# A change to a kernel

A Trainium2 kernel in Tile. Each change is traced through the code before it is run; then its result is given, and at the end why.

## The inputs

From the reference program:

~~~python
D_MODEL = 1024
BATCH = 1
SEQ = 1024
DEPTH = 2
GRID_W = 64
CTX_LEN = 256
MLA_HEADS = 8
MLA_NOPE = 64
MLA_ROPE = 32
MLA_V = 64
MLA_QK = MLA_NOPE + MLA_ROPE
MLA_WIDTH = MLA_HEADS * MLA_V
Q_RANK = 256
KV_RANK = 128
SC_WIDTH = 256
SC_K = 3
CF_WIDTH = 256
CF_K = 31
D_MIX = MLA_WIDTH + SC_WIDTH + CF_WIDTH
IN_SPLITS = (Q_RANK, KV_RANK, MLA_ROPE, MLA_WIDTH, SC_WIDTH, SC_WIDTH, SC_WIDTH, SC_WIDTH, 2 * CF_WIDTH, CF_WIDTH)
D_IN = Q_RANK + KV_RANK + MLA_ROPE + MLA_WIDTH + 4 * SC_WIDTH + 3 * CF_WIDTH
ROPE_THETA = 10000.0
Q_BLOCK = 128
EPS = 1e-6
LN_EPS = 1e-5
DEPTH_2 = 1
N_BRANCH = 3
BRANCH_WIDTH = 512
SSM_HEADS = 8
SSM_HEAD_DIM = 64
SSM_INNER = 512
SSM_GROUPS = 2
SSM_STATE = 128
SSM_CONV = 4
SSD_CHUNK = 128
SSM_XBC = SSM_INNER + 2 * SSM_GROUPS * SSM_STATE
SB_HEADS = 4
SB_HEAD_DIM = 128
SB_INNER = 512
SB_BLOCK = 128
GDN_HEADS = 4
GDN_HEAD_DIM = 128
GDN_INNER = 512
GDN_CONV = 4
GDN_CHUNK = 64
MOE_GROUPS = 4
EXPERTS_PER_GROUP = 8
N_EXPERTS = 32
def setup_inputs(seed=0):
    out = dict(first_inputs(seed))
    for name, value in second_inputs(seed + 1).items():
        if name != "x":
            out[name + "_2"] = value
    return out
def setup_inputs(seed=0):
    import zlib
    import numpy as np
    out = dict(_drawn_inputs(seed))
    spreads = {}
    factors = {'ctx': 4.997,
     'q_norm_w': 8.0,
     'kv_norm_w': 8.0,
     'q_head_norm_w': 8.0,
     'k_head_norm_w': 8.0,
     'cf_conv_b': 7.451,
     'cf_ln_w': 8.0,
     'cf_ln_b': 8.0,
     'cf_pw_b': 7.261,
     'b_ada_2': 3.131,
     'norm_mix_2': 8.0,
     'norm_ffn_2': 6.846,
     'ssm_conv_b_2': 33.77,
     'ssm_d_2': 64.0,
     'ssm_norm_2': 8.0,
     'sb_q_norm_2': 8.0,
     'sb_k_norm_2': 8.0,
     'gdn_a_log_2': 2.676,
     'gdn_norm_2': 8.0,
     'b_group_2': 25.211,
     'b_router_2': 8.0}
    for name, (base, spread) in spreads.items():
        noise = np.random.default_rng([zlib.crc32(name.encode()), seed]).standard_normal(out[name].shape)
        drawn = base * np.exp(spread * noise) if base else spread * noise
        out[name] = jnp.asarray(drawn.astype(out[name].dtype))
    for name, factor in factors.items():
        out[name] = (out[name] * factor).astype(out[name].dtype)
    return out
~~~

## The kernel

This version passes the check below. Parts that the changes do not touch are left out, as marked.

~~~python
import itertools
import math
from contextlib import ExitStack
import concourse.bass as bass
import concourse.tile as tile
from concourse import mybir
from concourse.masks import make_identity
F32 = mybir.dt.float32
F32R = mybir.dt.float32r
BF = mybir.dt.bfloat16
I32 = mybir.dt.int32
AF = mybir.ActivationFunctionType
# ... lines 13 to 15 left out
D = 1024
T = 1024
TC = 256
NT = D // 128
# ... lines 20 to 26 left out
PS1 = {"a": 4, "b": 3, "m": 1}
STATIC = 2
AHEAD2 = 3
# ... lines 30 to 42 stand in the diff
QK = 96
def f32(ap):
    return ap.bitcast(F32)
class Act:
    def __init__(self, k, name, nf, nt, dt=F32, pad=0, alt=False):
        self.alt = alt
# ... lines 49 to 52 left out
        self.slots = {}
# ... lines 54 to 61 left out
    def ap(self, f, t0=0, n=None):
# ... lines 63 to 65 left out
    def __init__(self, k, name, nf, nt, alt=False):
        self.hi = Act(k, name + "_hi", nf, nt, F32R, alt=alt)
        self.lo = Act(k, name + "_lo", nf, nt, F32R, alt=alt)
    def ap(self, f, t0=0, n=None):
# ... lines 70 to 79 left out
class Queue:
    def __init__(self):
        self.gens, self.credit = [], 0.0
    def add(self, gen):
        self.gens.append(gen)
    def step(self, rate=1.0):
        self.credit += rate
        while self.credit >= 1 and self.gens:
            self.credit -= 1
            try:
                if next(self.gens[0]) is False:
                    self.credit = 0.0
                    return
            except StopIteration:
                self.gens.pop(0)
        if not self.gens:
            self.credit = 0.0
    def drain(self):
        while self.gens:
            self.step()
class Ahead:
    def __init__(self, gen, n):
        self.gen, self.n = iter(gen), n
        self.done = []
    def more(self):
        self.done.extend(itertools.islice(self.gen, 1))
    def take(self):
        while len(self.done) <= self.n:
            n = len(self.done)
            self.more()
            if len(self.done) == n:
                break
        return self.done.pop(0)
class Kernel:
    def __init__(self, tc, ins, out):
        self.tc, self.nc, self.ins, self.out = tc, tc.nc, ins, out
        self.uid = 0
        self.bg, self.nq, self.late, self.pq = Queue(), Queue(), Queue(), Queue()
        self.ahead = 0
    def slot(self, name, dt=F32, alt=False):
        self.uid += 1
        pool = self.alt if alt and self.alt else self.big
        return pool.tile([128, SL], dt, name=f"{name}_{self.uid}", tag="s")
    def alt_pool(self, n):
        es = ExitStack()
        self.alt = es.enter_context(self.tc.tile_pool(name="alt", bufs=n, reuse_waits="tile"))
# ... lines 126 to 130 left out
    def mixer_pool(self):
        es = ExitStack()
        self.mpool = self.phase_pool = es.enter_context(
            self.tc.tile_pool(name="mixers", bufs=1, reuse_waits="tile"))
        return es
    def tmp(self, name, dt=F32, g="t", n=512):
        self.uid += 1
        pool = self.mpool if g in "msr" else self.phase_pool if g == "g" else self.tpool
        return pool.tile([128, n], dt, name=f"{name}_{self.uid}", tag=g, bufs=TBUFS[g])
# ... lines 140 to 142 left out
    def ps(self, name, g="a"):
        self.uid += 1
        return self.psum.tile([128, 512], F32, name=f"{name}_{self.uid}", tag=g, bufs=self.pbufs[g])
# ... lines 146 to 148 left out
        self.psum = es.enter_context(self.tc.tile_pool(name="ps" + "".join(bufs), bufs=1, space=PSUM, reuse_waits="tile"))
        return es
    def const(self, shape, name, dt=F32, tag=None, keep=False):
        pool = self.cpool if keep or not self.phase_pool else self.phase_pool
        return pool.tile(shape, dt, name=name, tag=tag or name, bufs=1)
    def split(self, hi, lo, src, scale=None, lo_eng=None):
# ... lines 155 to 161 left out
    def mm3(self, ps, pairs):
        nc = self.nc
        n = len(pairs)
# ... lines 165 to 177 stand in the diff
        self.split(hi[:, :a * m], lo[:, :a * m], raw[:, :a * m], lo_eng=eng)
        return view(hi), view(lo)
    def rsqrt(self, out, src, scale, eps):
        nc = self.nc
        nc.scalar.activation(out, src, AF.Sqrt, bias=eps[:out.shape[0]], scale=scale)
        nc.vector.reciprocal(out, out)
    def exp_ln(self):
        self.tc.keep_in_program_order(self.nc.scalar.preload_act_table_set("natural_log_exp_and_others"))
    def rsqrt_el(self, out, src, scale, eps):
        nc = self.nc
        nc.scalar.activation(out, src, AF.Ln, bias=eps[:out.shape[0]], scale=scale)
# ... lines 189 to 191 left out
        nc.scalar.activation(out, src, AF.Exp, scale=-1.0)
# ... lines 193 to 196 left out
        self.ident = self.const([128, 128], "ident")
        make_identity(nc, self.ident)
        self.ones = self.const([128, 128], "ones")
        nc.gpsimd.memset(self.ones, 1.0)
        self.eps = self.const([128, 1], "eps")
# ... lines 202 to 204 left out
    def vectors(self):
        nc, ins = self.nc, self.ins
        rows = []
        def add(name, ap, r, w=128):
            rows.append((name, ap, r, w))
        def v(name, l=None):
            a = ins[name]
            a = a if l is None else a[l]
            if len(a.shape) == 2:
                a = a.rearrange("k f -> (k f)")
            n = a.shape[0]
            return a.rearrange("(a p) -> a p", p=128), n // 128
        for nm in ("c", "c_2"):
            a, r = v(nm, 0)
# ... lines 219 to 230 stand in the diff
                   "sb_q_norm_2", "sb_k_norm_2", "gdn_conv_w_2", "gdn_norm_2"):
            a, r = v(nm, 0)
            add(nm, a, r)
        self.vcol = {}
        n = 0
        tiles = []
        cur, used = [], 0
        for name, ap, r, w in rows:
            if name is None or used + r > 128:
                tiles.append((cur, used))
# ... lines 241 to 243 left out
            cur.append((name, ap, r, w, used))
            used += r
        tiles.append((cur, used))
        total = sum(u for _, u in tiles)
        self.vt = self.const([128, total], "vt", keep=True)
        base = 0
        loaded = []
        for i, (cur, used) in enumerate(tiles):
            t = self.tmp("vrow", g="t" if i else "b")
# ... lines 253 to 259 stand in the diff
        for i, (t, used, base) in enumerate(loaded):
            p = self.ps("vps")
            nc.tensor.transpose(p[:, :used], t[:used, :128], self.ident[:used, :used])
# ... lines 263 to 265 left out
    def vec(self, name, i=None):
        c, r = self.vcol[name]
        return self.vt[:, c:c + r] if i is None else self.vt[:, c + i:c + i + 1]
    def cond(self, cols):
        nc = self.nc
        t = self.const([128, NT, 32], "cact" + cols[0])
        nc.vector.memset(t, 0.0)
        for i, nm in enumerate(cols):
            nc.scalar.activation(t[:, :, i:i + 1], self.vec(nm).rearrange("p (a o) -> p a o", o=1), AF.Silu)
        return t
    def mod_tile(self, name, r, m):
        return self.const([128, r, m], "mod" + name, keep=name == "2")
    def modulation(self, mod, w, bias, cact, m, groups, ahead=0):
        nc = self.nc
# ... lines 280 to 286 stand in the diff
                raws.append(rv)
            return raws
        loads = Ahead(map(load, [(chunks, kt) for chunks in groups for kt in range(0, NT, 2)]), ahead)
        for _ in range(ahead):
            loads.more()
        if ahead:
            yield
        for chunks in groups:
            p = self.ps("mps", "m")
            ng = len(chunks)
            for kt in range(0, NT, 2):
                raws = loads.take()
                for a in range(2):
                    for g in range(ng):
                        nc.tensor.matmul(p[32 * g:32 * g + 32], cact[:, kt + a, :], raws[g][:, a, :],
                                         start=(kt + a == 0), stop=(kt + a == NT - 1))
                yield
            rows = 32 * ng
            s = self.tmp("ms", g="b")
            nc.vector.tensor_copy(s[:rows], p[:rows])
            q = self.ps("mq", "m")
            for i in range(4):
                nc.tensor.transpose(q[:, i * 128:i * 128 + rows], s[:rows, i * 128:(i + 1) * 128],
                                    self.ident[:rows, :rows])
            bc, _ = self.vcol[bias]
            for g, j in enumerate(chunks):
                src = q.rearrange("p (i g c) -> p i g c", i=4, g=4)[:, :, g, :m]
                b = self.vt[:, bc + 4 * j:bc + 4 * j + 4].rearrange("p (r o) -> p r o", o=1).to_broadcast([128, 4, m])
                nc.vector.tensor_tensor(mod[:, 4 * j:4 * j + 4, :], src, b, op=ALU.add)
            yield
    def scale_shift(self, name, mod, i, norm, s0, b0):
        nc = self.nc
        t = self.const([128, 2, NT], "ss" + name, keep=name[0] == "2")
        nc.vector.scalar_tensor_tensor(t[:, 0, :], mod[:, s0:s0 + NT, i], 1.0, norm, op0=ALU.add, op1=ALU.mult)
        nc.vector.tensor_copy(t[:, 1, :], mod[:, b0:b0 + NT, i])
        return t
    def enter(self, S, X, src, t0, n):
# ... lines 324 to 348 stand in the diff
        if f == 0:
            S.acc = self.tmp("acc", g="n")
            nc.scalar.activation(S.acc[:, :n], x, AF.Square)
        else:
            sq = self.tmp("sq", g="b")
            nc.scalar.activation(sq[:, :n], x, AF.Square)
            nc.vector.tensor_add(S.acc[:, :n], S.acc[:, :n], sq[:, :n])
    def norm_sum(self, S, t0, n):
        nc = self.nc
        p = self.ps("np", "b")
        r = S.rs[t0]
        nc.tensor.matmul(p[:, :n], self.ones, r[:, :n], start=True, stop=True)
        self.rsqrt(r[:, :n], p[:, :n], 1.0 / D, self.eps)
# ... lines 362 to 371 left out
    def col_tiles(self, w, groups, streams, lead=0, late=0, ahead=0):
        wv = w.rearrange("(a p) f -> p a f", p=128)
        chunks = [(h, t0, min(512, nt - t0), ev) for h, nt, ev in streams for t0 in range(0, nt, 512)]
        def one(g, W, h, t0, n, ev):
            for c0 in g:
                p = self.ps("pj")
                wh, wl = W[c0]
# ... lines 379 to 381 left out
        W = {}
        first = [c0 for g in groups[:lead] for c0 in g]
# ... lines 384 to 404 left out
    def mixer_evac(self, l, nt, S):
        nc = self.nc
        S.z = Act(self, "z", 2, nt, pad=15)
        S.sc = Act(self, "sc", 2, nt, pad=1)
# ... lines 409 to 414 left out
        held = {}
        S.gates = set()
        def evac(c0, t0, n, p):
            def gate(f, func):
# ... lines 419 to 453 left out
    def mixer_conv(self, l, nt, S):
        nc, ins = self.nc, self.ins
        n0 = min(512, nt)
        acc = Act(self, "ca", 2, nt)
# ... lines 458 to 475 left out
        for t0 in range(0, nt, 512):
# ... lines 477 to 482 left out
            for i in range(2):
                a = acc.ap(i, t0, n)
                nc.vector.scalar_tensor_tensor(a, p[:, :n], -1.0 / 256, a, op0=ALU.mult, op1=ALU.add)
                sq = self.tmp("sq", g="b")
# ... lines 487 to 510 left out
    def short_conv(self, l, nt, S):
# ... lines 512 to 514 left out
        acc = Act(self, "cb", 2, nt)
# ... lines 516 to 533 left out
    def low_rank(self, l, h, nt, W, S):
        nc = self.nc
        S.cq = Split(self, "cq", 2, nt)
        S.ckv = Split(self, "ckv", 1, nt)
        S.kr = self.const([128, nt // 128, 32], f"kr{l}_{nt}", tag=f"kr{nt}")
        S.krss = self.const([128, nt // 128], f"krss{l}_{nt}", tag=f"krss{nt}")
        for t0 in range(0, nt, 512):
            n = min(512, nt - t0)
            nb = n // 128
            ss = self.small("ss", 8)
            raws = []
            for b in range(nb):
# ... lines 546 to 549 left out
                raw = self.tmp("lraw")
# ... lines 551 to 559 left out
            self.rsqrt(ss[:, :2 * nb], ss[:, :2 * nb], 1.0 / 256, self.eps)
            pt = [self.ps("lt", "b") for _ in range(3)]
            for b in range(nb):
                raw = raws[b]
                nc.vector.tensor_scalar(raw[:, :256], raw[:, :256], ss[:, 2 * b:2 * b + 1], None, op0=ALU.mult)
                nc.vector.tensor_scalar(raw[:, 256:384], raw[:, 256:384], ss[:, 2 * b + 1:2 * b + 2], None, op0=ALU.mult)
                for i in range(3):
                    nc.tensor.transpose(pt[i][:, b * 128:(b + 1) * 128], raw[:, i * 128:(i + 1) * 128], self.ident)
            for i in range(2):
                self.split(S.cq.hi.ap(i, t0, n), S.cq.lo.ap(i, t0, n), pt[i][:, :n], self.vec(f"q_norm_w{l}", i))
            self.split(S.ckv.hi.ap(0, t0, n), S.ckv.lo.ap(0, t0, n), pt[2][:, :n], self.vec(f"kv_norm_w{l}", 0))
            yield
    def rope_tables(self, l, which):
# ... lines 573 to 579 stand in the diff
            o = slice(16 * h, 16 * h + 16)
            x = slice(16 - 16 * h, 32 - 16 * h)
            nc.vector.tensor_tensor(t[:, :, 0, o], cs[:, :, 0, :], w[:, None, o].to_broadcast([128, 8, 16]), op=ALU.mult)
# ... lines 583 to 585 left out
    def rope_apply(self, x, nh, tab, tb, eng):
        w, t = tab
        if tb is None:
            eng.tensor_tensor(x, x, w[:, None, :].to_broadcast([128, nh, 32]), op=ALU.mult)
# ... lines 590 to 597 left out
        eng.tensor_tensor(x, x, sv, op=ALU.add)
    def up_weights(self, l):
        ins = self.ins
# ... lines 601 to 604 left out
    def make_q(self, l, t0, nt, W, S, rope):
        nc = self.nc
        wq, _ = W
        nb = min(512, nt - t0) // 128
        qs = []
        ss = self.small("ssq", 32)
# ... lines 611 to 632 left out
    def make_kv(self, l, nt, W, S, rope):
        nc = self.nc
        wk = W[1]
        S.v = []
        for t0 in range(0, nt, 512):
            nb = min(512, nt - t0) // 128
            ss = self.small("ssk", 32)
# ... lines 640 to 662 left out
            for b in range(nb):
# ... lines 664 to 666 left out
                eng = nc.gpsimd if b % 2 else nc.vector
# ... lines 668 to 673 left out
    def prep_k(self, l, pair, Sx, Sc, K):
        nc = self.nc
        sc = self.hw["k", l]
        rows = []
# ... lines 678 to 710 left out
    def prep_q(self, l, pair, S, t0, nb, K, nw, Q):
# ... lines 712 to 738 left out
        nc.tensor.transpose(pm[:2 * nb, :128], mx[:, :2 * nb], self.ident)
# ... lines 740 to 746 left out
    def attend(self, l, pair, t0, n, Q, K, nkb, vrows, S):
        nc = self.nc
# ... lines 749 to 754 stand in the diff
                e = pt[:, j * 512:j * 512 + n]
# ... lines 756 to 764 stand in the diff
            for j in range(2):
                s = self.ps("st")
                self.mm3(s[:, :n], [(K.blocks[j][kb], (hi[:97, j * n:(j + 1) * n], lo[:97, j * n:(j + 1) * n]))])
# ... lines 768 to 772 left out
            last = kb, pt
        values(*last)
        Q.po, Q.acc = po, acc
    def attend_end(self, l, pair, t0, n, Q, S):
        nc = self.nc
        po, acc = Q.po, Q.acc
# ... lines 779 to 788 left out
    def attention(self, l, Sx, Sc, queries):
# ... lines 790 to 805 left out
        for S in queries:
# ... lines 807 to 810 left out
        def ahead(i, n):
# ... lines 812 to 816 left out
        while 0 not in ready:
# ... lines 818 to 821 left out
        self.pq.drain()
        self.late.drain()
        self.bg.drain()
        yield
        end = None
        for i, (pair, S, t0, n) in enumerate(steps):
# ... lines 828 to 843 left out
        self.mods.drain()
        yield from self.attend_end(*end)
    def mixer_out(self, l, chunks, after):
# ... lines 847 to 874 left out
        for i, (S, nt, t0, xscr, scr_out, gate) in enumerate(chunks):
# ... lines 876 to 880 left out
            for o in range(NT):
                wh, wl = Ws.take()
# ... lines 883 to 905 left out
    def run(self, gen, rate=0.0, late=0.0):
        for _ in gen:
            if rate:
                self.bg.step(rate)
            if late:
                self.late.step(late)
    def first_block(self):
        nc, ins, tc = self.nc, self.ins, self.tc
# ... lines 914 to 928 left out
        vg = self.vectors()
        next(vg)
        ca = self.cond(["c", "c_ctx"])
        mods = [self.mod_tile("0", 24, 2), self.mod_tile("1", 24, 2)]
        ss = {}
        def scales(l):
            for i, nm in ((0, "x"), (1, "c")):
                ss[nm, l] = self.scale_shift(f"{nm}{l}", mods[l], i, self.vec(f"norm_w{l}"), 8, 0)
        xT, cT = Chunks(self, "xT", T, Act), Chunks(self, "cT", TC, Act)
        hx, hc = Chunks(self, "hx", T, Split), Chunks(self, "hc", TC, Split)
        def start(S, X, h, src, t0, n, scr, nm):
            yield from self.enter(S, X, src, t0, n)
            yield from self.norm_apply(h, X, S.rs[t0], t0, n, ss[nm, 0])
            for f in range(NT):
                nc.sync.dma_start(scr[f, :, t0:t0 + n], X.ap(f, t0, n))
# ... lines 944 to 978 stand in the diff
            Sc, Sx = L[l]
            ev, groups = self.mixer_evac(l, T, Sx)
            streams = [(hx, T, ev)]
            if not last:
                evc, _ = self.mixer_evac(l, TC, Sc)
                streams.append((hc, TC, evc))
            tiles = self.col_tiles(ins["w_in"][l], groups, streams, lead=2, late=LATE[l], ahead=LATE_AHEAD[l])
            nz = 8 if last else 12
# ... lines 987 to 992 stand in the diff
                    self.bg.add(conv(l, nt, S))
            self.mods = Queue()
            self.mods.add(self.modulation2() if last else rest_of_mods())
            for _ in tiles:
                self.bg.step(BG_RATE[l][0])
            WL = self.low_rank_weights(l)
            for S, h, nt in ((Sx, hx, T), (Sc, hc, TC)):
                self.run(self.low_rank(l, h, nt, WL, S), BG_RATE[l][1])
            for wh in ("q", "k"):
                self.rtab[wh, l] = self.rope_tables(l, wh)
            WU = self.up_weights(l)
            self.run(self.make_q(l, 0, T, WU, Sx, True), BG_RATE[l][1], LATE_RATE[l][0])
# ... lines 1005 to 1014 left out
            def norm(S, t0, n, last=last, box=box, Sx=Sx):
                nm, nt = ("x", T) if S is Sx else ("c", TC)
# ... lines 1017 to 1021 left out
            self.attention_done = lambda: self.run(att)
            for late in att:
                if late:
                    next(out)
            self.run(out)
            hx, hc = box["x"], box.get("c")
        while len(self.nq.gens) > 1:
            self.nq.step()
        self.xs = xs[2]
        return hx
    def modulation2(self):
        ca = self.cond(["c_2"])
# ... lines 1034 to 1040 stand in the diff
        nc = self.nc
        t = self.const([128, 128], name) if dt == F32 else self.tmp(name, g="b")[:, :128]
        nc.gpsimd.memset(t, yes)
# ... lines 1044 to 1047 left out
        r = self.const([128, 128], name + "r", dt)
        nc.vector.tensor_copy(r, t)
        return r
    def row_const(self, t, src):
        self.nc.gpsimd.dma_start(t, bass.AP(tensor=src.tensor, offset=src.offset,
                                            ap=[[0, 128], [1, src.shape[-1]]]))
    def consts2(self):
        nc, ins = self.nc, self.ins
# ... lines 1056 to 1075 left out
        for o, nm in ((0, "ssm_dt_bias_2"), (8, "gdn_dt_bias_2"), (12, "ssm_a_log_2"), (20, "gdn_a_log_2")):
# ... lines 1077 to 1085 left out
    def small_cols(self, h):
        nc = self.nc
        w = self.ins["w_in_2"][0].rearrange("(a p) f -> p a f", p=128)
        raw = self.slot("sw")
# ... lines 1090 to 1098 left out
        for t0 in (0, 512):
# ... lines 1100 to 1103 left out
            q = self.ps("sq")
# ... lines 1105 to 1147 left out
    def proj2(self, h):
        nc, ins = self.nc, self.ins
# ... lines 1150 to 1187 left out
        tiles = self.col_tiles(w, [(c,) for c in order], [(h, T, lambda c0, *a: evs[c0](c0, *a))], lead=1)
# ... lines 1189 to 1191 left out
        self.nq.drain()
        yield
        for i, _ in enumerate(tiles):
# ... lines 1195 to 1205 left out
        yield from self.col_tiles(w, [(c,) for c in order], [(h, T, lambda c0, *a: evs[c0](c0, *a))], lead=0)
# ... lines 1207 to 1213 left out
        yield from self.col_tiles(w, [(c,) for c in order], [(h, T, lambda c0, *a: evs[c0](c0, *a))], lead=0)
# ... lines 1215 to 1230 left out
    def sb_v(self, h):
        nc = self.nc
        wv = self.ins["w_in_2"][0].rearrange("(a p) f -> p a f", p=128)
        W = [self.weight("sbw", wv[:, 2 * i:2 * i + 2, 2568:3080]) for i in range(4)]
# ... lines 1235 to 1242 left out
    def sb_tile(self, part, hd):
        nc = self.nc
        def ev(c0, t0, n, p):
            r = self.tmp("sbr")
            nc.scalar.copy(r[:, :n], p)
            sq = self.tmp("sbq", g="b")
# ... lines 1249 to 1257 left out
    def sb_head(self, hd):
        nc = self.nc
        rows = []
# ... lines 1261 to 1277 left out
        for half in (0, 1):
            q0 = 512 * half
            po = self.ps("sbo", "d")
            R = self.tmp("sbR", g="s")
# ... lines 1282 to 1328 left out
    def mamba(self):
        nc = self.nc
        S = self.const([128, 8, 64], "mstate")
        nc.vector.memset(S, 0.0)
        for c in range(8):
# ... lines 1334 to 1405 left out
            sq = self.tmp("msq", g="m")
# ... lines 1407 to 1420 left out
    def gdn(self):
# ... lines 1422 to 1428 left out
        for c in range(8):
# ... lines 1430 to 1434 left out
            for i in range(2):
# ... lines 1436 to 1442 left out
                sq = self.tmp("gsq", g="m")
# ... lines 1444 to 1475 left out
        B, X, XT, W = (self.slot("gB" + str(i)) for i in range(4))
# ... lines 1477 to 1505 left out
        S = C([128, 512], "gstate")
        nc.vector.memset(S, 0.0)
        yield
        for c in range(8):
# ... lines 1510 to 1518 left out
            P, Q = PQ[0][c % 2][:, 0:512], PQ[0][c % 2][:, 512:1024]
# ... lines 1520 to 1548 left out
            for lv in range(2):
# ... lines 1550 to 1554 left out
                W = self.tmp("gW", g="m")
# ... lines 1556 to 1562 left out
                if lv == 0:
# ... lines 1564 to 1568 left out
                    Q = Q2
                P = P2
                yield
            kb = self.tmp("gkb", g="m")
# ... lines 1573 to 1598 left out
            sq = self.tmp("gsq", g="m")
# ... lines 1600 to 1609 left out
    def branches(self):
# ... lines 1611 to 1637 left out
        for _ in load(0):
# ... lines 1639 to 1642 left out
        for i, b, o, q, t0 in steps:
            if (o, q, t0) == (0, 0, 0):
                nxt.drain()
# ... lines 1646 to 1649 left out
            if q == 0 and t0 == 0:
                wh, wl = Ws.take()
# ... lines 1652 to 1669 left out
        nc, ins = self.nc, self.ins
# ... lines 1671 to 1692 left out
        self.before = C([128, 128], "before", BF)
# ... lines 1694 to 1705 left out
    def router_weights(self):
        nc = self.nc
        ss = self.ss2["f"]
# ... lines 1709 to 1715 left out
    def mix_out(self, h_rows, x_rows):
        nc, ins = self.nc, self.ins
        gate = self.mod2[:, 16:24, 0]
        class Box:
            pass
        R = self.routes = Box()
        big = self.slot("rt")
        v3 = lambda o, n: big[:, o:o + NT * n].rearrange("p (a e) -> p a e", a=NT)
        R.pos, R.w = v3(0, 32), v3(256, 32)
        R.sel = self.const([128, NT, 32], "sel", BF)
        ss = self.ss2["f"]
        shift = []
        self.exp_ln()
        post = Queue()
        def logits(xT, hT, o, p, acc):
            x = xT.ap(o)
            nc.gpsimd.tensor_scalar(hT.ap(o), x, ss[:, 0, o:o + 1], None, op0=ALU.mult)
            sq = acc[0] if o == 0 else self.tmp("sq", g="b")
# ... lines 1734 to 1740 left out
        def after(xT, hT, pl, acc, t0):
# ... lines 1742 to 1748 left out
            rs = self.small("rs", 4)
# ... lines 1750 to 1755 left out
            for src in (hT, xT):
                for b in range(4):
# ... lines 1758 to 1771 left out
                    nc.sync.dma_start((h_rows if src is hT else x_rows)[t, :], r[:, :D])
                    yield
                if src is hT:
                    for _ in ch:
                        pass
# ... lines 1777 to 1779 left out
        def load_x(key):
            o, t0 = key
            x = self.tmp("xr", g="g")
            nc.sync.dma_start(x, self.xs[o, :, t0:t0 + 512])
# ... lines 1784 to 1790 stand in the diff
            xT, hT = Act(self, "xo", NT, 512), Act(self, "ho", NT, 512)
            pl = self.ps("lg", "c")
            acc = [self.tmp("acc", g="n")]
            for o in range(NT):
                wh, wl = Ws.take()
                x = xs.take()
                p = self.ps("po")
                self.mm3(p, [((wh[:, f, :], wl[:, f, :]), y.ap(f)) for f in range(NT)])
                nc.vector.scalar_tensor_tensor(xT.ap(o), p, gate[:, o:o + 1], x, op0=ALU.mult, op1=ALU.add)
# ... lines 1800 to 1810 stand in the diff
        room = self.slot("ch")
        used = [0]
# ... lines 1813 to 1817 left out
        V.tensor_tensor(L, p[:, :, 0:36], rs[:, :, None].to_broadcast([128, 4, 36]), op=ALU.mult)
# ... lines 1819 to 1821 left out
        def first(x, n, m):
# ... lines 1823 to 1867 left out
        before = self.const([128, NT + 1, 32], "cumsel", BF)
# ... lines 1869 to 1877 left out
        R.cnt = self.const([128, 32], "cnt")
# ... lines 1879 to 1883 left out
        V.tensor_tensor(d, r, R.pos, op=ALU.subtract)
        V.tensor_tensor(d, d, R.sel, op=ALU.mult)
        V.tensor_tensor(R.pos, R.pos, d, op=ALU.add)
    def overflow(self, R):
        V = self.nc.vector
        C = self.const
        n = 16
        c = self.tmp("ov")
        cv = c[:, 0:224].rearrange("p (e m) -> p e m", e=32)
        V.tensor_tensor(cv, R.cnt[:, :, None].to_broadcast([128, 32, 7]),
                        self.thr[:, None, :].to_broadcast([128, 32, 7]), op=ALU.is_gt)
        a, b = C([128, 32], "ova"), C([128, 32], "ovb")
        V.tensor_reduce(a, cv, axis=AX.X, op=ALU.add)
        for s in (1, 2, 4, 8, 16):
            V.tensor_copy(b[:, 0:s], a[:, 0:s])
            V.tensor_tensor(b[:, s:], a[:, s:], a[:, :32 - s], op=ALU.add)
            a, b = b, a
        le = self.tmp("le").rearrange("p (j e) -> p j e", j=n)
        ab = a[:, None, :].to_broadcast([128, n, 32])
        V.tensor_tensor(le, ab, self.iota[:, 0:n, None].to_broadcast([128, n, 32]), op=ALU.is_le)
        R.xe, R.xo, R.xa = C([128, n], "xe"), C([128, n], "xo"), C([128, n], "xa")
        V.tensor_reduce(R.xe, le, axis=AX.X, op=ALU.add)
        V.tensor_scalar(R.xe, R.xe, 31.0, None, op0=ALU.min)
        V.tensor_tensor(le, le, ab, op=ALU.mult)
        V.tensor_reduce(R.xo, le, axis=AX.X, op=ALU.max)
        V.scalar_tensor_tensor(R.xo, R.xo, -1.0, self.iota[:, 0:n], op0=ALU.mult, op1=ALU.add)
        V.tensor_scalar(R.xo, R.xo, 1.0, 7.0, op0=ALU.add, op1=ALU.min)
        V.tensor_scalar(R.xo, R.xo, 128.0, None, op0=ALU.mult)
        V.tensor_tensor(R.xa, self.iota[:, 0:n], a[:, 31:32].to_broadcast([128, n]), op=ALU.is_lt)
        R.xi = C([128, n], "xi", I32)
        V.tensor_copy(R.xi, R.xe)
        m = C([128, 1], "morf")
        V.tensor_scalar(m, a[:, 31:32], float(-STATIC), 0.0, op0=ALU.add, op1=ALU.max)
        R.more = C([128, 1], "more", I32)
        V.tensor_copy(R.more, m)
    def slots_of(self, pos, aux):
# ... lines 1920 to 1929 left out
        idx = self.small("idx", 1, I32)
# ... lines 1931 to 1943 left out
        V.tensor_tensor(t, R.pos, eb, op=ALU.mult)
        V.tensor_reduce(px, t, axis=AX.X, op=ALU.add)
        V.tensor_scalar(px, px, off, None, op0=ALU.subtract)
        V.tensor_tensor(t, R.w, eb, op=ALU.mult)
# ... lines 1948 to 1953 left out
    def expert_loads(self, e):
        ins = self.ins
        if not isinstance(e, int):
            sel = lambda nm: ins[nm][0][bass.DynSlice(e, 1)].rearrange("o k f -> (o k) f")
        else:
            sel = lambda nm: ins[nm][0][e]
        g, u, d = (sel(nm).rearrange("(a p) f -> p a f", p=128) for nm in ("w_gate_2", "w_up_2", "w_down_2"))
# ... lines 1961 to 1970 stand in the diff
        return int(self.nw > WALT)
    def weight_order(self):
        last = None
        for b in range(32 + STATIC):
            e = b
            if b >= 32:
                e = self.nc.values_load(self.routes.xi[0:1, b - 32:b - 31], engines=[mybir.EngineType.SP],
                                        min_val=0, max_val=31)
            u, d = self.expert_loads(e)
            yield from u
            if last:
                yield from last
            last = d
        yield from last
# ... lines 1985 to 1999 left out
    def expert_up(self, x, take):
        nc = self.nc
        hi, lo = x
        ps = self.ps("eg"), self.ps("eu")
        for i in range(4):
            for p in ps:
                wh, wl = take()
                for a in range(2):
                    k = 2 * i + a
                    ks = slice(k * 128, k * 128 + 128)
                    nc.tensor.matmul(p, hi[:, ks], wh[:, a, :], start=(k == 0), stop=False)
                    nc.tensor.matmul(p, hi[:, ks], wl[:, a, :], start=False, stop=False)
                    nc.tensor.matmul(p, lo[:, ks], wh[:, a, :], start=False, stop=(k == 7))
        s = self.tmp("es")
        nc.scalar.activation(s, ps[0], AF.Silu)
        nc.vector.tensor_tensor(s, s, ps[1], op=ALU.mult)
        return s
    def expert_down(self, s, w, idx, take, gate, out_rows):
        nc = self.nc
        t = self.slot("et", F32R)
        p = self.ps("et", "b")
        for i in range(4):
            nc.tensor.transpose(p[:, i * 128:(i + 1) * 128], s[:, i * 128:(i + 1) * 128], self.ident)
        self.split(t[:, 0:512], t[:, 512:1024], p)
        ps = self.ps("ey", "c"), self.ps("ey", "c")
        for k in range(4):
            wh, wl = take()
            th, tl = t[:, k * 128:(k + 1) * 128], t[:, 512 + k * 128:640 + k * 128]
            for c in range(2):
                self_w = wh[:, 0, c * 512:(c + 1) * 512], wl[:, 0, c * 512:(c + 1) * 512]
                nc.tensor.matmul(ps[c], th, self_w[0], start=(k == 0), stop=False)
                nc.tensor.matmul(ps[c], th, self_w[1], start=False, stop=False)
                nc.tensor.matmul(ps[c], tl, self_w[0], start=False, stop=(k == 3))
        y = self.slot("y")
        for c in range(2):
            cs = slice(c * 512, c * 512 + 512)
            nc.vector.scalar_tensor_tensor(y[:, cs], ps[c], w, gate[:, cs], op0=ALU.mult, op1=ALU.mult)
        nc.gpsimd.indirect_dma_start(out=out_rows, out_offset=bass.IndirectOffsetOnAxis(ap=idx[:, :1], axis=0),
                                     in_=y[:, :D], in_offset=None, compute_op=ALU.add)
    def experts(self, h_rows, out_rows):
        nc, tc = self.nc, self.tc
        R = self.routes
        SP = [mybir.EngineType.SP]
        gate = self.slot("gB")
        for c in range(2):
            p = self.ps("gb", "b")
            for i in range(4):
                r = 40 + 4 * c + i
                nc.tensor.transpose(p[:, i * 128:(i + 1) * 128], self.mod2[:, r, 0:1].to_broadcast([128, 128]), self.ident)
            nc.scalar.copy(gate[:, c * 512:(c + 1) * 512], p)
# ... lines 2050 to 2059 stand in the diff
        def prepare(b):
            if b < len(blocks):
                meta[b] = slots(b)
                rows[b] = self.expert_in(meta[b][0], h_rows)
        prepare(0)
        prepare(1)
        xT[0] = self.expert_T(rows.pop(0))
        prev = None
        for b in blocks:
            s = self.expert_up(xT.pop(b), take)
# ... lines 2070 to 2080 left out
        xs = self.const([128, 4], "xsel")
        ei = self.const([128, 1], "xsi", I32)
        n = nc.values_load(R.more[0:1, 0:1], min_val=0, max_val=15 - STATIC)
        with tc.For_i(0, n, 1) as _:
# ... lines 2085 to 2089 left out
                nc.vector.tensor_reduce(xs[:, i:i + 1], t, axis=AX.X, op=ALU.add)
            nc.vector.tensor_copy(ei, xs[:, 0:1])
            e = nc.values_load(ei[0:1, 0:1], engines=SP, min_val=0, max_val=31)
# ... lines 2093 to 2100 stand in the diff
        self.s_gqkv = scr("s_gqkv", [12, 128, T])
        self.s_xbc = scr("s_xbc", [8, 128, T])
        self.s_z = scr("s_z", [4, 128, T])
# ... lines 2104 to 2113 left out
        self.ahead = AHEAD2
# ... lines 2115 to 2117 left out
        for _ in self.proj2(h):
            self.convs.step(2.2)
            if self.phase and not started:
                self.convs.drain()
# ... lines 2122 to 2128 left out
        q1.drain()
        q2.drain()
# ... lines 2131 to 2134 left out
            self.cpool = es.enter_context(tc.tile_pool(name="const", bufs=1))
            self.tpool = es.enter_context(tc.tile_pool(name="tmp", bufs=1))
# ... lines 2137 to 2169 left out
    arrays, ins = {}, {}
# ... lines 2171 to 2173 left out
        ins[name] = nc.dram_tensor(f"in_{name}_dram", a.shape, _mybir.dt.from_np(a.dtype), kind="ExternalInput").ap()
# ... lines 2175 to 2179 left out
~~~

## The check

Each version is built for the chip and then run in the instruction-level simulator with its race detector on. The run must end, and the outputs must be finite and agree with the reference within bounds. A version can fail by a data race, a semaphore race, a deadlock, NaN or inf, wrong values, a read of memory that it has not written, or a refusal by the build. The simulator fills memory that was never written with NaN and refuses most reads of bytes that still belong to an earlier tile. Tile gives a tile its slot at its first write; tiles of one tag take their slots in the order in which the code first writes them, while other ready work may be reordered; a deadlock over slots is found when the kernel is built.

## Change 1, to the kernel above

~~~diff
--- before.py
+++ after.py
@@ -30,13 +30,15 @@
 AHEAD_B = 2
 AHEAD_O = 2
 AHEAD_M = 2, 1
+MOD_A = 1, 1, 1
 RATE_A = 2.6, 2.2
 LATE = 6, 6
 LATE_AHEAD = 1, 1
 LATE_RATE = (0, 0, 0.25, 0.25), (0, 0, 0.25, 0.25)
 BG_RATE = (5.0, 1.0, 1.0), (4.2, 1.0, 1.0)
 MODS = (0, 0.4), (0, 0.4)
-LOOK = 7
+LOOK = 4
+LOOK_R = 8
 PRE = {5: 1, 6: 1, 7: 1}
 WALT = 3
 H = 8
@@ -165,13 +167,17 @@
         for i, ((lh, ll), (rh, rl)) in enumerate(pairs):
             nc.tensor.matmul(ps, lh, rh, start=(i == 0), stop=False)
             nc.tensor.matmul(ps, lh, rl, start=False, stop=False)
-            nc.tensor.matmul(ps, ll, rh, start=False, stop=(i == n - 1))
+            self.projected = nc.tensor.matmul(ps, ll, rh, start=False, stop=(i == n - 1)).ins
     def weight(self, name, src, eng=None, alt=0):
-        nc = self.nc
+        return self.weight_split(*self.weight_load(name, src, alt), eng=eng, alt=alt)
+    def weight_load(self, name, src, alt=0):
         a, m = src.shape[1], src.shape[2]
+        raw = self.slot(name, alt=alt > 0)
+        self.nc.sync.dma_start(raw[:, :a * m].rearrange("p (a m) -> p a m", a=a), src)
+        return name, raw, a, m
+    def weight_split(self, name, raw, a, m, eng=None, alt=0):
+        nc = self.nc
         view = lambda t: t[:, :a * m].rearrange("p (a m) -> p a m", a=a)
-        raw = self.slot(name, alt=alt > 0)
-        nc.sync.dma_start(view(raw), src)
         hi, lo = self.slot(name + "h", F32R, alt > 1), self.slot(name + "l", F32R, alt > 1)
         self.nsplit = getattr(self, "nsplit", 0) + 1
         eng = eng or (nc.gpsimd if self.nsplit % 3 == 0 else nc.vector)
@@ -219,12 +225,16 @@
             add(nm, a, r)
         a, r = v("c_ctx")
         add("c_ctx", a, r)
+        for nm in ("norm_w", "b_mod"):
+            a, r = v(nm, 0)
+            add(nm + "0", a, r)
         add(None, None, 0)
         for l in (0, 1):
             for nm in ("norm_w", "b_mod", "q_norm_w", "kv_norm_w", "cf_conv_b", "cf_ln_w", "cf_ln_b",
                        "cf_pw_b", "sc_conv_w", "cf_conv_w"):
-                a, r = v(nm, l)
-                add(f"{nm}{l}", a, r)
+                if f"{nm}{l}" not in ("norm_w0", "b_mod0"):
+                    a, r = v(nm, l)
+                    add(f"{nm}{l}", a, r)
             for nm in ("q_head_norm_w", "k_head_norm_w"):
                 add(f"{nm}{l}", ins[nm][l:l + 1], 1, QK)
         for nm in ("b_ada_2", "norm_mix_2", "norm_ffn_2", "ssm_conv_w_2", "ssm_conv_b_2", "ssm_norm_2",
@@ -253,7 +263,7 @@
             if any(w != 128 for _, _, _, w, _ in cur):
                 nc.vector.memset(t[:, :128], 0.0)
             for j, (name, ap, r, w, o) in enumerate(cur):
-                (nc.scalar if i else nc.sync).dma_start(t[o:o + r, :w], ap)
+                (nc.gpsimd if i else nc.sync).dma_start(t[o:o + r, :w], ap)
                 self.vcol[name] = (base + o, r)
             loaded.append((t, used, base))
             base += used
@@ -280,7 +290,7 @@
         def load(key):
             raws = []
             for j in key[0]:
-                raw = self.slot("mw")
+                raw = self.slot("mw", alt=ahead > 0)
                 rv = raw[:, :1024].rearrange("p (a n) -> p a n", a=2)
                 nc.sync.dma_start(rv, w[key[1] * 128:(key[1] + 2) * 128, j * 512:(j + 1) * 512]
                                   .rearrange("(a p) n -> p a n", p=128))
@@ -324,25 +334,26 @@
         nc = self.nc
         rows = []
         for tb in range(n // 128):
-            r = self.slot("xrow", alt=True)
+            r = self.slot("xrow")
             nc.sync.dma_start(r[:, :D], src[t0 + tb * 128:t0 + (tb + 1) * 128, :])
             rows.append(r)
         yield
         X.make(t0)
-        ss = self.ps("ss", "b")
+        acc = self.tmp("rs", g="n" if n > TC else "t")[:, :n]
         for f in range(NT):
             p = self.ps("tp")
             for b in range(n // 128):
-                nc.tensor.transpose(p[:, b * 128:(b + 1) * 128], rows[b][:, f * 128:(f + 1) * 128], self.ident)
+                self.entered = nc.tensor.transpose(p[:, b * 128:(b + 1) * 128], rows[b][:, f * 128:(f + 1) * 128],
+                                                   self.ident).ins
             x = X.ap(f, t0, n)
             (nc.scalar.copy if f % 3 else nc.vector.tensor_copy)(x, p[:, :n])
-            sq = self.tmp("sq", g="b")
-            nc.vector.tensor_tensor(sq[:, :n], x, x, op=ALU.mult)
-            nc.tensor.matmul(ss[:, :n], self.ones, sq[:, :n], start=(f == 0), stop=(f == NT - 1))
-            yield
-        r = self.tmp("rs", g="n")
-        self.rsqrt(r[:, :n], ss[:, :n], 1.0 / D, self.eps)
-        S.rs[t0] = r
+            sq = self.tmp("sq", g="b")[:, :n] if f else acc
+            nc.scalar.activation(sq, x, AF.Square)
+            if f:
+                nc.vector.tensor_tensor(acc, acc, sq, op=ALU.add)
+            yield
+        S.rs[t0] = acc
+        self.norm_sum(S, t0, n)
         yield
     def norm_acc(self, S, f, x, n):
         nc = self.nc
@@ -573,7 +584,7 @@
         nc, ins = self.nc, self.ins
         w = self.const([128, 32], f"rw{which}{l}", tag=f"rw{which}")
         src = ins[which + "_head_norm_w"][l:l + 1, 64:96]
-        nc.gpsimd.dma_start(w, bass.AP(tensor=src.tensor, offset=src.offset, ap=[[0, 128], [1, 32]]))
+        nc.sync.dma_start(w, bass.AP(tensor=src.tensor, offset=src.offset, ap=[[0, 128], [1, 32]]))
         t = self.const([128, 8, 2, 32], f"rt{which}{l}", tag=f"rt{which}")
         cs = self.rope
         for h in range(2):
@@ -749,6 +760,7 @@
         hi, lo = Q.hi, Q.lo
         po = self.ps("po")
         acc = [self.tmp("pa"), self.tmp("pa")]
+        first = []
         def values(kb, pt):
             for j in range(2):
                 hd = 2 * pair + j
@@ -756,9 +768,9 @@
                 nc.tensor.matmul(po[64 * j:64 * j + 64, :n], vrows[kb][:, hd * 64:hd * 64 + 64], e,
                                  start=(kb == 0), stop=(kb == nkb - 1))
                 if kb == 0:
-                    nc.gpsimd.tensor_copy(acc[j][:, :n], e)
+                    first.append(e)
                 else:
-                    nc.gpsimd.tensor_add(acc[j][:, :n], acc[j][:, :n], e)
+                    nc.gpsimd.tensor_add(acc[j][:, :n], first[j] if kb == 1 else acc[j][:, :n], e)
         last = None
         for kb in range(nkb):
             pt = self.slot("pt")
@@ -944,35 +956,35 @@
             yield
         gens = [start(Sx, xT, hx, ins["x"][0], 0, 512, xs[0], "x"), start(Sx, xT, hx, ins["x"][0], 512, 512, xs[0], "x"),
                 start(Sc, cT, hc, ins["ctx"][0], 0, TC, cs[0], "c")]
-        for g in gens:
+        mg = self.modulation(mods[0], ins["w_mod"][0], "b_mod0", ca, 2, [[2, 3, 0, 1]], 4)
+        for g in gens + [mg]:
             next(g)
-        mg = self.modulation(mods[0], ins["w_mod"][0], "b_mod0", ca, 2, [[2, 3, 0, 1]], 4)
-        next(mg)
         for g in gens:
             for _ in range(NT + 1):
                 next(g)
-        for _ in range(4):
-            next(mg)
-        for _ in vg:
-            pass
-        self.run(mg)
+        with tc.issue_after(self.entered):
+            self.run(mg)
         scales(0)
         for _ in range(NT):
             next(gens[0])
         for g in gens[1:] + gens[:1]:
             self.nq.add(g)
-        self.rope = self.const([128, 8, 2, 16], "rope")
-        nc.sync.dma_start(self.rope, ins["rope"].rearrange("(a p) c f -> p a c f", p=128))
-        self.rtab, self.hw = {}, {}
-        for l in (0, 1):
-            for wh in ("q", "k"):
-                t = self.const([128, 1], f"hw{wh}{l}")
-                nc.vector.memset(t, 1.0)
-                nc.vector.tensor_copy(t[:64], self.vec(f"{wh}_head_norm_w{l}", 0)[:64])
-                self.hw[wh, l] = t
+        def later():
+            with tc.issue_after(self.projected):
+                for _ in vg:
+                    pass
+            self.rope = self.const([128, 8, 2, 16], "rope")
+            nc.sync.dma_start(self.rope, ins["rope"].rearrange("(a p) c f -> p a c f", p=128))
+            self.rtab, self.hw = {}, {}
+            for l in (0, 1):
+                for wh in ("q", "k"):
+                    t = self.const([128, 1], f"hw{wh}{l}")
+                    nc.vector.memset(t, 1.0)
+                    nc.vector.tensor_copy(t[:64], self.vec(f"{wh}_head_norm_w{l}", 0)[:64])
+                    self.hw[wh, l] = t
         def rest_of_mods():
-            yield from self.modulation(mods[0], ins["w_mod"][0], "b_mod0", ca, 2, [[4, 5]])
-            yield from self.modulation(mods[1], ins["w_mod"][1], "b_mod1", ca, 2, [[2, 3, 0, 1], [4, 5]])
+            yield from self.modulation(mods[0], ins["w_mod"][0], "b_mod0", ca, 2, [[4, 5]], MOD_A[0])
+            yield from self.modulation(mods[1], ins["w_mod"][1], "b_mod1", ca, 2, [[2, 3, 0, 1], [4, 5]], MOD_A[1])
             scales(1)
         for l in (0, 1):
             last = l == 1
@@ -987,6 +999,8 @@
             for i in range(nz):
                 next(tiles)
                 self.nq.step(4.0)
+                if l == 0 and i == 0:
+                    later()
             self.nq.drain()
             for conv in (self.mixer_conv, self.short_conv):
                 for S, nt in ((Sx, T), (Sc, TC))[:2 - last]:
@@ -1034,7 +1048,7 @@
         self.mod2 = self.mod_tile("2", 48, 1)
         self.ss2 = {}
         yield from self.modulation(self.mod2, self.ins["w_ada_2"][0], "b_ada_2", ca, 1,
-                                   [[0, 1, 2, 3], [4, 5, 6, 7], [8, 9, 10, 11]])
+                                   [[0, 1, 2, 3], [4, 5, 6, 7], [8, 9, 10, 11]], MOD_A[2])
         for nm, norm, s0, b0 in (("m", "norm_mix_2", 8, 0), ("f", "norm_ffn_2", 32, 24)):
             self.ss2[nm] = self.scale_shift("2" + nm, self.mod2, 0, self.vec(norm), s0, b0)
     def tri_mask(self, name, cmp, step_p, step_f, yes, no, dt=F32):
@@ -1784,7 +1798,15 @@
             return x
         Ws = self.out_weights
         xs = Ahead(map(load_x, [(o, t0) for t0 in (0, 512) for o in range(NT)]), 2)
-        self.expert_weights = Ahead(self.weight_order(), LOOK - 1)
+        raws = self.expert_raws = Ahead(self.weight_order(), LOOK_R)
+        def splits():
+            while True:
+                try:
+                    raw = raws.take()
+                except IndexError:
+                    return
+                yield self.weight_split(*raw)
+        self.expert_weights = Ahead(splits(), LOOK - 1)
         self.nw = 0
         for ci, t0 in enumerate((0, 512)):
             y = self.merged[ci]
@@ -1800,11 +1822,16 @@
                 post.step(3.0)
                 post.add(logits(xT, hT, o, pl, acc))
                 for _ in range(PRE.get(o, 0) if ci else 0):
-                    self.expert_weights.more()
+                    self.expert_raws.more()
                 if ci == 0 and o == 4:
                     shift.append(self.row_of("mr", ss[:, 1, :]))
             post.add(after(xT, hT, pl, acc, t0))
-        post.drain()
+        for i in itertools.count():
+            if not post.gens:
+                break
+            post.step()
+            if i % 3 == 0 and len(self.expert_weights.done) <= LOOK:
+                self.expert_weights.more()
     def choose(self, p, rs, tb, R):
         nc = self.nc
         V = nc.vector
@@ -1961,10 +1988,10 @@
         def up():
             for i in range(4):
                 for src in (g, u):
-                    yield self.weight("wg", src[:, 2 * i:2 * i + 2, :], alt=self.walt())
+                    yield self.weight_load("wg", src[:, 2 * i:2 * i + 2, :], alt=self.walt())
         def down():
             for i in range(4):
-                yield self.weight("wd", d[:, i:i + 1, :], alt=self.walt())
+                yield self.weight_load("wd", d[:, i:i + 1, :], alt=self.walt())
         return up(), down()
     def walt(self):
         self.nw += 1
@@ -2050,10 +2077,10 @@
         blocks = range(32 + STATIC)
         take = self.expert_weights.take
         def slots(b):
+            if b == 16:
+                self.overflow(R)
             if b < 32:
                 return self.slots_of(R.pos[:, :, b], self.aux[:, :, b, :])
-            if b == 32:
-                self.overflow(R)
             j = b - 32
             return self.extra_slots(R, R.xe[:, j:j + 1], R.xo[:, j:j + 1], R.xa[:, j:j + 1])
         meta, rows, xT = {}, {}, {}
@@ -2093,8 +2120,8 @@
             u, d = self.expert_loads(e)
             idx, w = self.extra_slots(R, xs[:, 0:1], xs[:, 1:2], xs[:, 2:3])
             x = self.expert_T(self.expert_in(idx, h_rows))
-            s = self.expert_up(x, lambda: next(u))
-            self.expert_down(s, w, idx, lambda: next(d), gate, out_rows)
+            s = self.expert_up(x, lambda: self.weight_split(*next(u)))
+            self.expert_down(s, w, idx, lambda: self.weight_split(*next(d)), gate, out_rows)
     def second_block(self, h):
         nc, tc = self.nc, self.tc
         scr = lambda name, shape: nc.dram_tensor(name, shape, F32, kind="Internal").ap()
~~~

### Trace

1. Hunks in diff order.
- Constants: MOD_A added, LOOK 7 to 4, LOOK_R = 8.
- `mm3` stores its last matmul's `.ins`.
- `weight` is cut into `weight_load` (raw slot, DMA) and `weight_split` (hi/lo slots).
- `norm_w0` and `b_mod0` move to the first row tile. Later row tiles load from gpsimd.
- `mw` raws go to the alt pool when ahead > 0.
- `enter`: `xrow` moves to the big pool; squares go to ACT; the sum lives in `acc` (tag "n" or "t"); `norm_sum` finishes.
- The rope weight DMA moves to sync.
- `attend`: no copy at kb 0, and the first add takes two probability tiles.
- `first_block`: modulation follows the entry transposes; the rest of `vg`, rope and hw move into `later()`.
- Expert weights: a raw lookahead and a split lookahead. `overflow` moves to b == 16. The dynamic loop splits in its lambdas.

2. `weight` passes `*self.weight_load(name, src, alt)`, a tuple (name, raw, a, m), with eng and alt as keywords. The signature `weight_split(self, name, raw, a, m, eng=None, alt=0)` matches, and `view` is rebuilt from a and m. Expert splits omit alt. They used alt of 0 or 1 before, and `alt > 1` is false for both, so hi/lo stay in big. Same shapes and bytes.

3. Are first-tile columns written before modulation reads them? Rows: c 8, c_2 8, c_ctx 8, norm_w0 8, b_mod0 24, total 56, then the None flush. `next(vg)` is followed by `self.cond(["c", "c_ctx"])`, so the first tile's columns are written there. `modulation` reads `b_mod0` and `scales(0)` reads `norm_w0`, both now in that tile. The `not in` test stops a second entry overwriting `vcol`.

4. Remaining row tiles: layer 0 gives 2+1+2+2+2+2+6+62+2 = 81. Layer 1 adds 8 and 24 (113), then 2+1+2+2+2+2 (124). Its `sc_conv_w` would reach 130 and opens a tile: 6+62+2+48+8 = 126, and `norm_ffn_2` opens the last. So three vrow tiles use tag "t", and they now stay live until `later()`.

5. Does the context `acc`, also tag "t", starve? It makes four live "t" tiles. A shortage could close a cycle: acc waits for vrow transposes, these stand behind `self.projected`, which needs hx, hence modulation, whose `ms` follows the context `sq` tiles in tag "b". TBUFS is left out, but `low_rank` fills `raws` with nb = 4 `lraw` tiles, all read after the later `self.rsqrt(ss...)`. So "t" has at least four buffers, and this count fits. Whether `norm_apply` takes another "t" tile is in left-out lines; that stays open as a risk.

6. `enter` for f = 0: `sq = acc`, Square writes acc, no add. For f = 1..7: Square into a "b" tile, then the add. S.rs[t0] = acc; `norm_sum` multiplies ones by r into PSUM "b", then Sqrt from PSUM writes r. The matmul reads r before the overwrite; Tile tracks that WAR. Ones times the partition sums gives the same sum as the eight accumulated matmuls did. Slices `[:, :n]` of an n-wide AP are legal. PSUM is read only by ACT.

7. Generator counts: the first `next` yields after the row DMAs, then NT yields, then one after `norm_sum`. The loop takes NT + 1 = 9, so each gen stops just after `norm_sum`, before `norm_apply` reads `ss[nm, 0]`. `scales(0)` then fills it. `mg`'s first next issues four loads and yields; `run(mg)` finishes it.

8. Slots: the first `mg` holds 4 keys times 4 raws = 16 alt tiles; `xrow` holds 4+4+2 = 10 big tiles. Big held 16 `mw` there before, so its load falls. With alt smaller than 16, a later `mw` DMA waits for earlier matmuls. These need only the first raws, cact and `entered`, whose chain runs through `xrow`, PSUM "a" and copies, none in alt. No cycle. For MOD_A = 1 the same argument holds: matmuls on load k never need load k+1. PSUM "m" is still used in turn by `mps` and `mq`.

9. `issue_after(self.entered)`: entered is the last context transpose, traced already, and the edge is on PE only. No earlier traced instruction needs `mg`. `issue_after(self.projected)` needs an `mm3` before `later()`. No `mm3` is printed earlier in the block; it must occur in the first `next(tiles)`. That body is left out, though nz of 12 against 8 (three chunks against two) points to one projection per yield. `vps` follows `pj` in tag "a", in the edge's own direction.

10. Who reads what `later()` writes? `self.rope` and `self.rtab` are first used at `rope_tables`, after all tiles; `self.hw` in `prep_k`; conv vectors after `nq.drain()`. All come after trip i = 0. The gpsimd row DMAs are plain copies. The sync broadcast DMA has a repeated source, which the Trainium skill's DMA page allows; only a destination must name each element once.

11. `attend`: kb 0 appends e for j = 0, 1. At kb 1 acc[j] is first written as first[j] + e; at kb 2 acc[j] is read. With nkb = 1 acc would stay unwritten, but the 256 context tokens alone give two blocks. The kb 0 slot is held one trip longer. GpSimd reads SBUF only.

12. Expert lookahead: PRE takes 3 raws (nw 1..3, big); later ones have nw > 3, alt. The post loop at i = 0 calls `more`, so `raws.take` fills to 9 and pops one. Splits stop at LOOK + 1 = 5, ten hi/lo tiles, below the fourteen that 7 splits held before. During post those ten meet post's own tiles, where PRE's three whole weights stood before; the big total is left out. An alt raw waiting for a slot depends on splits that do not need it. At the end `raws.take` pops an empty list, IndexError is caught, and the generator returns.

13. Does `values_load` see `xi` in time? Block 32's up weights start at index 8 + 12*31 = 380. At most 13 weights are ahead, so raw 380 is asked for near weight 367, the down part of block 29 after block 30's up. `overflow` is traced when slots(16) is prepared, far earlier. Its inputs R.cnt and `self.thr` precede the experts. `extra_slots` at 32 and 33 reads the results of `overflow` from persistent const tiles. Order u(b), d(b-1) is unchanged.

14. Dynamic loop: each lambda loads then splits one weight, 8 up and 4 down, as before. The post loop ends because every step advances a generator by one credit.

15. No printed line gives a fault. The riskiest new access is the context `acc` in tag "t" beside three long-lived vrow tiles; the four simultaneous `lraw` tiles show room for that count, with `norm_apply` unseen. A slot deadlock there, or in big during post, is the main alternative. The forecast is a pass.

Verdict before the run: it passes the check (chance of passing: 70 in 100).

### Result

The version passed the check.

## Why change 1 passed

A near version deadlocked:

~~~text
DeadlockException: Deadlock detected!
Tile rs_74_344 (needed by I-350, InstActivation from kernel.py::345) is waiting for a slot of tag 'n' of pool 'tmp' (bufs=2); all of that tag's slots are held by rs_32_186, rs_53_265.
Tile sq_89_391 (needed by I-392, InstActivation from kernel.py::345) is waiting for a slot of tag 'b' of pool 'tmp' (bufs=5); all of that tag's slots are held by sq_78_355, sq_80_362, sq_82_369, sq_85_377, sq_87_384.
Tile rwq1_9191 (needed by I-9192, InstDMACopy from kernel.py::581) is waiting for a slot of tag 'rwq' of pool 'alt' (bufs=1); all of that tag's slots are held by rwq0_2738.
[cut]
~~~

From that version to this one (the hunks that bear on the fault; 13 others are left out):

~~~diff
--- before.py
+++ after.py
@@ -334,5 +340,5 @@
         yield
         X.make(t0)
-        acc = self.tmp("rs", g="n")[:, :n]
+        acc = self.tmp("rs", g="n" if n > TC else "t")[:, :n]
         for f in range(NT):
             p = self.ps("tp")
~~~

The riskiest line is `acc = self.tmp("rs", g="n" if n > TC else "t")[:, :n]`. Three entries each first write an accumulator at f = 0, and each lives until `norm_apply`. That needs `scales(0)`, hence `self.run(mg)`, whose `s = self.tmp("ms", g="b")` comes in tag order after all the entries' `sq` tiles.

In the near version all three use "n". The message gives `bufs=2`, held by `rs_32_186` and `rs_53_265`, while `rs_74_344`, the context's, waits. Its adds cannot run, so five context squares hold all of "b" and `sq_89_391` waits. `ms` stands behind it, so modulation, and the release of the two x sums, never comes. The links through `ms` and `norm_apply` follow from the code; the message names only the held tags. The `rwq1_9191` line is likely downstream.

The context is 256 long, so here its sum goes to "t" and the cycle is cut. "t" has room: `low_rank` keeps four `lraw` tiles live, and three `vrow` tiles plus this sum are four.

The kernel before the change also wrote three `rs` tiles in "n", but only at the end of each entry. Its squares were freed by the ones matmul into PSUM, so "b" kept moving and modulation could run. The rule, slots at first write in tag order, is the stated one of the builder.

On a chip. No chip run of this version is shown, and a pass in the simulator leaves that open.

The trace in hindsight. Step 5 decided it: it tests the context sum's tag and draws the right loop, through `ms` behind the `sq` tiles in "b". It asks this only of "t", and no step says that "n" is left with exactly the two x halves, where the near version died with three sums on two buffers. So the main risk was half closed.

In step 6, "PSUM is read only by ACT" holds for `norm_sum` alone: `enter` still copies `p` out of PSUM on VectorE at f = 0, 3 and 6, which does no harm. The recount finds no other false step: 56 rows first, 81, 113, 124 and 126 in step 4, 16 and 10 tiles in step 8, 380 and 367 in step 13.

Step 3 (where `next(vg)` stops), step 5 (`norm_apply`, TBUFS) and step 9 (`self.projected` set in the first `next(tiles)`) lean on left-out lines. The pass settles these doubts for the build, and the big-pool doubt of step 12.

To carry over. When an accumulator's first write moves from the end of a loop to its start, count the instances of its tag that live until a later stage, and check whether that stage's own tiles queue behind the loop's temporaries in another tag.
